# Two-layer transformer trunk with modulation, two gated attention branches and an MLP

A Trainium2 kernel in Tile, and a series of changes to it. Each change is traced through the code, then its result is given.

The kernel runs two layers over 512 tokens held as four tiles of 128 rows, and splits fp32 operands into float32r high and low parts so that `mm3` makes each of its products from three matmuls. `ada` reduces a row block of `ada_w` against `cbc` into one column of `modT[l]`; `affine` and `grow` later read those columns as norm scales and residual gates. A slot loop interleaves the qkv products, their rotation and transposes (`post1`, `post2`, `turn`, `kl`), the stages of both attention branches and the gate products. After it come the gate and branch projections, `w_out`, and an MLP in eight groups of four blocks. Tile's tracked dependencies order the data, pools with tags bound the live tiles, and the `Ordered` wrappers can chain each engine's instructions in code order.

## The inputs

The reference program's inputs, by name, type and shape:

~~~text
x: float32 [1, 512, 1024]
c: float32 [1, 1024]
positions: int32 [1, 512]
ada_w: float32 [2, 1024, 6144]
ada_b: float32 [2, 6144]
norm_mix_g: float32 [2, 1024]
norm_mlp_g: float32 [2, 1024]
w_in: float32 [2, 1024, 7424]
qk_gain_a: float32 [2, 2, 64]
lambda_a: float32 [2, 4, 64]
subln_g_a: float32 [2, 128]
qk_gain_b: float32 [2, 2, 64]
w_branch_a: float32 [2, 1024, 1024]
w_branch_b: float32 [2, 256, 1024]
gate_bias: float32 [2, 2048]
w_out: float32 [2, 1024, 1024]
w_mlp_up: float32 [2, 1024, 4096]
w_mlp_down: float32 [2, 4096, 1024]
~~~

## The kernel

This version passes the check below. Parts that the changes do not touch are left out, as marked.

~~~python
import math
from contextlib import ExitStack
import numpy as np
import concourse.bass as bass
import concourse.tile as tile
from concourse import mybir
from concourse._compat import with_exitstack
F32 = mybir.dt.float32
R32 = mybir.dt.float32r
BF = mybir.dt.bfloat16
I32 = mybir.dt.int32
AF = mybir.ActivationFunctionType
OP = mybir.AluOpType
AX = mybir.AxisListType
DEPTH = 2
D = 1024
NT = 4
KT = 8
HEADS = 8
NFF = 32
FCH = 4
EPS = 1e-6
NEG = -1e30
ROT = 16
THETA = 500000.0
NB_Q = 14
def _pi_parts():
    two_pi = 2.0 * math.pi
    c1 = round(two_pi * 2.0 ** 8) / 2.0 ** 8
    c2 = round((two_pi - c1) * 2.0 ** 19) / 2.0 ** 19
    c3 = two_pi - c1 - c2
    return c1, c2, c3
@with_exitstack
def trunk(ctx, tc, x, c, pos, cols, rows, ada_w, w_qkv, w_gate, w_ba, w_bb, w_out, w_up, w_down, out):
    nc = tc.nc
    pool = lambda name, bufs=1, space=bass.MemoryType.SB: ctx.enter_context(
        tc.tile_pool(name=name, bufs=bufs, space=space))
    PS = bass.MemoryType.PSUM
# ... lines 39 to 52 left out
    def nosync(after, before):
        tc.add_manual_dep(after.ins, before.ins.name,
                          mybir.DependencyInfo(mybir.DependencyClass.NoSync,
                                               mybir.DependencyReason.DATA), reason="order")
    small = lambda shape, name: smallp.tile(shape, F32, name=name, tag="s")
# ... lines 58 to 60 left out
        def __init__(self, eng):
            self.eng, self.last = eng, None
        def __getattr__(self, name):
            f = getattr(self.eng, name)
            def call(*a, **k):
                ins = f(*a, **k)
                if ordered["on"] and self.last is not None:
                    nosync(ins, self.last)
                self.last = ins
                return ins
            return call
    T_, V_, S_, G_ = Ordered(nc.tensor), Ordered(nc.vector), Ordered(nc.scalar), Ordered(nc.gpsimd)
    E_ = Ordered(nc.sync)
    matmul = T_.matmul
    transpose = T_.transpose
    big = lambda shape, dt, name: bigp.tile(shape, dt, name=name, tag="big")
    turns = [0]
    def acc(wide=True):
        turns[0] += 1
        if wide and turns[0] % 5 >= 2:
            return ssp.tile([128, 512], F32, name="acc", tag="s")
        return accp.tile([128, 512], F32, name="acc", tag="acc")
    tps = lambda: tpp.tile([128, 4, 128], F32, name="tp", tag="tp")
    cbc = consts.tile([128, D], F32, name="cbc")
    crow = rawp.tile([128, D], F32, name="crow", tag="raw")[0:1]
    E_.dma_start(crow, c)
    post = consts.tile([128, NT], I32, name="post")
    nc.scalar.dma_start(post, pos)
    colt = consts.tile([128, DEPTH, 81], F32, name="colt")
    nc.scalar.dma_start(colt, cols)
    gains = consts.tile([128, DEPTH, 2, 2, 64], F32, name="gains")
# ... lines 92 to 94 left out
    modT = [consts.tile([128, 48], F32, name=f"modT{l}") for l in range(DEPTH)]
    sg = consts.tile([128, DEPTH], F32, name="sg")
    nlam = consts.tile([128, DEPTH], F32, name="nlam")
    ii = sp.tile([128, 128], F32, name="ii", tag="y")
    G_.iota(ii, pattern=[[-1, 128]], base=0, channel_multiplier=1, allow_small_or_imprecise_dtypes=True)
    identr = consts.tile([128, 128], R32, name="identr")
    V_.tensor_scalar(identr, ii, 0.0, None, op0=OP.is_equal)
    ident = identr.bitcast(F32)
    ones = sp.tile([1, 128], F32, name="ones", tag="y")
    V_.memset(ones, 1.0)
    half_neg = consts.tile([128, 8], F32, name="half_neg")
    V_.memset(half_neg, -0.5)
    sqs = [consts.tile([128, 4, 65], F32, name=f"sq{i}") for i in range(2)]
# ... lines 108 to 111 left out
    def load_x(t, src):
        xt = big([128, D], F32, "xt")
        E_.dma_start(xt, src[t])
        return xt
    def ada(l, j, far=False, pool_=False):
        raw = big([128, D], F32, "raw") if far else rawp.tile([128, D], F32, name="raw", tag="raw")
        E_.dma_start(raw, ada_w[l, j])
        m, bias = modT[l][:, j:j + 1], adab[l][:, j:j + 1]
        def add():
            S_.activation(raw, raw, AF.Copy, accum_out=m)
            V_.tensor_add(m, m, bias)
        if pool_:
            G_.tensor_mul(raw, raw, cbc)
            return add
        else:
            ins = V_.tensor_tensor_reduce(raw, raw, cbc, 1.0, bias, OP.mult, OP.add, m)
            if floor[0] is not None:
                nosync(ins, floor[0])
    lam_init = [0.8 - 0.6 * math.exp(-0.3 * l) for l in range(DEPTH)]
    def lambdas():
        lamt = sp.tile([128, DEPTH, 2, 2, 64], F32, name="lamt", tag="f512", bufs=6)
        E_.dma_start(lamt, bass.AP(tensor=rows.tensor, offset=rows.offset + 512, ap=[[0, 128], [1, 512]]))
        for l in range(DEPTH):
            d2 = small([128, 2], "d2")
            lj = sp.tile([128, 2, 64], F32, name="lj", tag="y")
# ... lines 137 to 144 left out
    sn = consts.tile([128, NT, 8], F32, name="sn")
    cs = consts.tile([128, NT, 8], F32, name="cs")
    nsn = consts.tile([128, NT, 8], F32, name="nsn")
    def angles():
# ... lines 149 to 151 left out
        kt4 = sp.tile([128, 4, NT, 8], F32, name="kt4", tag="y")
# ... lines 153 to 167 left out
        def sines():
            S_.activation(sn, ang, AF.Sin)
            S_.activation(cs, kk, AF.Sin)
            V_.tensor_scalar(nsn, sn, -1.0, None, op0=OP.mult)
        return sines
    GT = consts.tile([128, NT, 4, 64], F32, name="GT")
    ST = consts.tile([128, NT, 2, 4, 16], F32, name="ST")
# ... lines 175 to 190 left out
    mask0 = consts.tile([128, 7, 128], BF, name="mask0")
    mask12 = consts.tile([128, 2, 128], BF, name="mask12")
    def masks():
        ii = sp.tile([128, 128], F32, name="ii", tag="y")
        G_.iota(ii, pattern=[[-1, 128]], base=0, channel_multiplier=1, allow_small_or_imprecise_dtypes=True)
        mf = pp.tile([128, 7, 128], F32, name="mf", tag="p")
# ... lines 197 to 207 left out
    def split_w(src, n=1024, scale=None, eng=None, spare=False):
        raw = rawp.tile([128, 1024], F32, name="raw", tag="raw")
        E_.dma_start(raw[:, :n], src)
        if spare:
            hi, lo = (big([128, 1024], R32, n_) for n_ in ("wh", "wl"))
        else:
            hi, lo = (wp.tile([128, 1024], R32, name=n_, tag=n_) for n_ in ("wh", "wl"))
        if scale is None:
            S_.activation(hi[:, :n], raw[:, :n], AF.Copy)
            (eng or V_).tensor_sub(lo[:, :n], raw[:, :n], hi[:, :n].bitcast(F32))
        else:
            S_.activation(hi[:, :n], raw[:, :n], AF.Copy, scale=scale)
            V_.scalar_tensor_tensor(lo[:, :n], raw[:, :n], scale, hi[:, :n].bitcast(F32),
                                           op0=OP.mult, op1=OP.subtract)
        return hi, lo
    def mm3(o, sh, sl, mh, ml, start, stop):
        matmul(o, sh, mh, start=start, stop=False)
        matmul(o, sh, ml, start=False, stop=False)
        matmul(o, sl, mh, start=False, stop=stop)
    def rsq(o, ms):
        G_.tensor_scalar(ms[:, 0:1], ms[:, 0:1], ms[:, 1:2], EPS, op0=OP.add, op1=OP.add)
        G_.tensor_tensor(o, ms[:, 0:1], half_neg[:, :1], op=OP.pow)
    def square(xt, ms, hf):
        junk = sp.tile([128, 512], BF, name="junk", tag="f512", bufs=6)
        S_.activation(junk, xt[:, 512 * hf:512 * hf + 512], AF.Square, scale=1.0 / 32.0, accum_out=ms[:, hf:hf + 1])
    def norm(l, m, t, xt, ms, aT, pairs):
        st = {}
        def scale():
            st["rs"] = small([128, 1], "rs")
            square(xt, ms, 1)
            rsq(st["rs"], ms)
        def scaled():
            st["n"] = big([128, D], F32, "n")
            V_.tensor_scalar(st["n"], xt, st["rs"], None, op0=OP.mult)
        def turn(qs=range(2)):
# ... lines 243 to 245 left out
            for q in qs:
# ... lines 247 to 249 left out
                h32 = sp.tile([128, 4, 128], F32, name="h32", tag="f512", bufs=6)
# ... lines 251 to 255 left out
                for i in range(2):
                    hi, lo = pairs[2 * q + i]
                    V_.tensor_sub(lo[:, :, cols_], h32[:, 2 * i:2 * i + 2], hi[:, :, cols_].bitcast(F32))
        return scale, scaled, turn
    def order(on):
        ordered["on"] = on
        if on:
            for e in (T_, V_, S_, G_, E_):
                e.last = None
        else:
            floor[0] = V_.last
    def affine(l, m):
        aT = small([128, KT], "aT")
        sc = modT[l][:, 24 * m + 8:24 * m + 16]
        V_.scalar_tensor_tensor(aT, sc, 1.0, gnorm[l, m], op0=OP.add, op1=OP.mult)
        return aT
    def grow(l, m):
        g = pp.tile([128, D], F32, name="grow", tag="p")
        before = T_.last
        for q in range(2):
            tp = tps()
            for k in range(4):
                j = 24 * m + 16 + 4 * q + k
                ins = transpose(tp[:, k], modT[l][:, j:j + 1].to_broadcast([128, 128]), ident)
                if before is not None:
                    nosync(ins, before)
            S_.activation(g[:, 512 * q:512 * q + 512], tp.rearrange("p a b -> p (a b)"), AF.Copy)
        return g
    def qkv(l, p, ab, hT):
        w, kv, sts = [], [], []
        def outer(kt):
            if kt == 0:
                begin()
                for t in range(NT):
                    pool_, tag = ((ssp, "s"), (ssp, "s"), (ssp, "s"), (pvp, "pv"))[t]
                    sts[t]["ps"] = pool_.tile([128, 512], F32, name="acc", tag=tag)
            wh, wl = w[kt // 2]
            cw = slice(384 * (kt % 2), 384 * (kt % 2) + 384)
            for t in range(NT):
                tk = slice(128 * t, 128 * t + 128)
                mm3(sts[t]["ps"][:, :384], hT[kt][0][:, tk], hT[kt][1][:, tk], wh[:, cw], wl[:, cw],
                    kt == 0, kt == KT - 1)
        def load(i, spare=False):
            w.append(split_w(w_qkv[l, p, i], 768, spare=spare))
        def begin():
            kv.extend([big([128, 2, 512], R32, "q2"), big([128, 2, 512], R32, "k2"),
                       halfp.tile([128, 512], R32, name="kl", tag="half"),
                       halfp.tile([128, NT, 128], F32, name="v", tag="half")])
        def slot(t):
            st = {}
            sts.append(st)
            tk = slice(128 * t, 128 * t + 128)
            def part(k0, k1, f=None):
                if k0 == 0:
                    if t == 0:
                        begin()
                    st["ps"] = acc(4 * p + t in WIDE[l])
                for kt in range(k0, k1):
                    wh, wl = w[kt // 2]
                    cw = slice(384 * (kt % 2), 384 * (kt % 2) + 384)
                    mm3(st["ps"][:, :384], hT[kt][0][:, tk], hT[kt][1][:, tk], wh[:, cw], wl[:, cw],
                        kt == 0, kt == KT - 1)
                if k1 == KT and f is not None:
                    f(st["ps"][:, 384:512])
            def post1():
                ps, v = st["ps"], kv[3]
                ps4 = ps[:, :256].rearrange("p (a d) -> p a d", d=64)
                sq = sqs[sqn[0] % 2]
                sqn[0] += 1
                S_.activation(sq[:, :, :64], ps4, AF.Square, scale=0.125)
                S_.activation(v[:, t], ps[:, 256:384], AF.Copy)
                ms = small([128, 4], "ms4")
                rs = small([128, 4], "rs4")
                V_.reduce_sum(ms, sq, axis=AX.X)
                G_.tensor_tensor(rs, ms, half_neg[:, :4], op=OP.pow)
                y = st["y"] = sp.tile([128, 4, 64], F32, name="y", tag="y")
                g = GT[:, t, 2 * ab:2 * ab + 2][:, :, None].to_broadcast([128, 2, 2, 64])
                V_.tensor_mul(y.rearrange("p (a b) d -> p a b d", b=2),
                              ps4.rearrange("p (a b) d -> p a b d", b=2), g)
                sw = sp.tile([128, 4, 2, 8], F32, name="sw")
                V_.tensor_mul(sw, ps4[:, :, :16].rearrange("p a (h d) -> p a h d", h=2)[:, :, ::-1],
                              ST[:, t, ab].rearrange("p a (h d) -> p a h d", h=2))
                V_.tensor_add(y[:, :, :16], y[:, :, :16], sw.rearrange("p a h d -> p a (h d)"))
                G_.tensor_mul(y, y, rs[:, :, None].to_broadcast([128, 4, 64]))
            def post2():
                y = st["y"]
                T = sp.tile([128, 12, 64], R32, name="T", tag="T", bufs=3)
                S_.activation(T[:, 0:10:3], y, AF.Copy)
                V_.tensor_copy(T[:, 5:9:3], y[:, 2:4])
                V_.tensor_sub(T[:, 1:3], y[:, 0:2], T[:, 0:4:3].bitcast(F32))
                V_.tensor_sub(T[:, 10:12], y[:, 2:4], T[:, 6:10:3].bitcast(F32))
                st["T"] = T.rearrange("p a d -> p (a d)")
            def turn():
                q2, k2, kl, _ = kv
                T = st["T"]
                tp = tps()
                for i, a in enumerate((0, 128, 320, 512)):
                    transpose(tp[:, i].bitcast(R32), T[:, a:a + 128], identr)
                S_.activation(q2[:, :, tk], tp[:, 0:2], AF.Copy)
                S_.activation(k2[:, :, tk], tp[:, 2:4], AF.Copy)
            def turn_kl(o):
                transpose(o.bitcast(R32), st["T"][:, 640:768], identr)
                V_.tensor_copy(kv[2][:, tk], o)
            return {"bank": lambda: st["ps"],
                    "parts": [lambda f: part(0, 3), lambda f: part(3, 6), lambda f: part(6, 8, f)],
                    "turn": turn, "kl": turn_kl, "post1": post1, "post2": post2}
        return {"kv": kv, "load": load, "outer": outer, "slots": [slot(t) for t in range(NT)]}
    last_exp = [None]
    def scores(o, c, qt, kv, ks):
        q2, k2, kl, _ = kv
        matmul(o, q2[:, c, qt], k2[:, c, ks], start=True, stop=False)
        r = slice(64 * c, 64 * c + 64)
        matmul(o, q2[r, c, qt], kl[r, ks], start=False, stop=True)
    def to_T(src, dst):
        tp = tps()
        for t in range(NT):
            transpose(tp[:, t], src[:, t], ident)
        tpf = tp.rearrange("p a b -> p (a b)")
        S_.activation(dst[:, 0], tpf, AF.Copy)
        V_.tensor_sub(dst[:, 1], tpf, dst[:, 0].bitcast(F32))
    def att_a(l, kv, oaT):
        st = {}
        def begin():
            st["pv"] = pvp.tile([128, NT, 128], F32, name="pv", tag="pv")
            st["r"] = small([128, NT, 2], "r0")
        def tile_(t):
            u = {}
            qt = slice(128 * t, 128 * t + 128)
            def score():
                if t == 0:
                    begin()
                nm = small([128, 2], "nm")
                p = u["p"] = pp.tile([128, 2, 512], F32, name="p", tag="p")
                sm = u["sm"] = small([128, 2], "sm")
                ss = [ssp.tile([128, 512], F32, name="s", tag="s") for _ in range(2)]
                for cc in range(2):
                    scores(ss[cc], cc, qt, kv, slice(0, 512))
                    V_.reduce_max(nm[:, cc:cc + 1], ss[cc], axis=AX.X, negate=True)
                    last_exp[0] = S_.activation(p[:, cc], ss[cc], AF.Exp, bias=nm[:, cc:cc + 1],
                                                accum_out=sm[:, cc:cc + 1])
            def mix():
                p, sm, r2 = u["p"], u["sm"], st["r"][:, t]
                V_.reciprocal(r2, sm)
                rho = small([128, 1], "rho")
                V_.scalar_tensor_tensor(rho, sm[:, 0:1], nlam[:, l:l + 1], r2[:, 1:2], op0=OP.mult, op1=OP.mult)
                V_.scalar_tensor_tensor(p[:, 0], p[:, 1], rho, p[:, 0], op0=OP.mult, op1=OP.add)
            def turn():
                tp = tps()
                for k in range(4):
                    transpose(tp[:, k], u["p"][:, 0, 128 * k:128 * k + 128], ident)
                u["wT"] = sp.tile([128, 4, 128], F32, name="wT", tag="f512", bufs=6)
                S_.activation(u["wT"], tp, AF.Copy)
            def value():
                for k in range(4):
                    matmul(st["pv"][:, t], u["wT"][:, k], kv[3][:, k], start=k == 0, stop=k == 3)
            def leave():
                pv = st["pv"]
                if t == 0:
                    st["so"] = small([128, NT], "so")
                    st["o"] = sp.tile([128, NT, 128], F32, name="o", tag="f512", bufs=6)
                o = st["o"]
                S_.activation(o[:, t], pv[:, t], AF.Square, scale=st["r"][:, t, 0:1],
                              accum_out=st["so"][:, t:t + 1])
                S_.activation(o[:, t], pv[:, t], AF.Copy)
                if t == NT - 1:
                    after()
            return {"score": (0, score), "mix": (0, mix), "turn": (2, turn), "value": (2, value),
                    "leave": (3, leave)} | ({"out": (4, lambda: to_T(st["o"], oaT))} if t == NT - 1 else {})
        def after():
            r0, so, o = st["r"][:, :, 0], st["so"], st["o"]
            G_.tensor_scalar(so, so, 1.0 / 128.0, EPS, op0=OP.mult, op1=OP.add)
            f = small([128, NT], "f")
            G_.tensor_tensor(f, so, half_neg[:, :NT], op=OP.pow)
            G_.tensor_mul(f, f, r0)
            G_.tensor_mul(o, o, f[:, :, None].to_broadcast([128, NT, 128]))
        return [tile_(t) for t in range(NT)]
    def att_b(kvs, obT):
        st = {}
        def begin():
            st["pv"] = pvp.tile([128, NT, 2, 64], F32, name="pvb", tag="pv")
            st["sum"] = small([128, NT, 2], "sall")
        def tile_(t, hd):
            u = {}
            qt = slice(128 * t, 128 * t + 128)
            hc = slice(64 * hd, 64 * hd + 64)
            def score():
                if t == 0 and hd == 0:
                    begin()
                s0 = ssp.tile([128, 512], F32, name="s0", tag="s")
                s1 = ssp.tile([128, 512], F32, name="s1", tag="s")
                scores(s0, hd, qt, kvs[0], slice(0, 512))
                for g in (1, 2):
                    scores(s1[:, 128 * g - 128:128 * g], hd, qt, kvs[g], qt)
                e = u["e"] = pp.tile([128, 6, 128], F32, name="e", tag="p")
# ... lines 450 to 460 left out
            def turn():
                u["wT"] = []
                for a, n in ((0, 4), (4, 2)):
                    tp = tps()
                    for k in range(n):
                        transpose(tp[:, k], u["e"][:, a + k], ident)
                    wt = sp.tile([128, 4, 128], F32, name="wT", tag="f512", bufs=6)
                    S_.activation(wt[:, :n], tp[:, :n], AF.Copy)
                    u["wT"].append(wt)
            def value():
                pv = st["pv"]
                for k in range(4):
                    matmul(pv[:, t, hd], u["wT"][0][:, k], kvs[0][3][:, k, hc], start=k == 0, stop=False)
                for g in (1, 2):
                    matmul(pv[:, t, hd], u["wT"][1][:, g - 1], kvs[g][3][:, t, hc],
                           start=False, stop=g == 2)
            return {"score": (0, score), "turn": (1, turn), "value": (1, value)} | (
                {"leave": (2, after), "out": (3, lambda: to_T(st["o"], obT))}
                if t == NT - 1 and hd == 1 else {})
        def after():
            rb = small([128, NT, 2], "rb")
            V_.reciprocal(rb, st["sum"])
            o = st["o"] = sp.tile([128, NT, 128], F32, name="ob", tag="f512", bufs=6)
            V_.tensor_mul(o.rearrange("p t (a d) -> p t a d", a=2), st["pv"],
                                 rb[:, :, :, None].to_broadcast([128, NT, 2, 64]))
        return [tile_(t, hd) for t in range(NT) for hd in range(2)]
    def proj_T(w, kts, srcT, o=None):
        ps = acc() if o is None else o
        for i, kt in enumerate(kts):
            wh, wl, c0 = w[i]
            cw = slice(c0, c0 + 128)
            mm3(ps, wh[:, cw], wl[:, cw], srcT[kt][:, 0], srcT[kt][:, 1], i == 0, i == len(kts) - 1)
        return ps
    HI = V_
    NRAW = 3
    SPILL = 2
    POOLED = (2,5)
    spilled = dram.tile([KT, 2, 128, 512], F32, name="spilled")
    EARLY = 3
    LAG = 2
    STRIDE = 2
    WIDE = ([*range(18, 25)], [*range(13), *range(18, 25)])
    POST = 90
    TURN = 18
    FIRST = 0
    AHEAD = 4
    def halves(hT):
        pairs = [[big([128, 2, 512], R32, "hT") for _ in range(2)] for _ in range(KT // 2)]
        hT.extend((pairs[kt // 2][0][:, kt % 2], pairs[kt // 2][1][:, kt % 2]) for kt in range(KT))
        return pairs
    def prepare(l):
        hT = []
        return hT, [qkv(l, p, int(p < 6), hT) for p in range(NB_Q)]
    def first_norm():
        nT = [big([128, 2, 512], F32, "nT") for _ in range(4)]
        rs, ns = {}, {}
        def scale(t):
            ms = small([128, 2], "ms")
            rs[t] = small([128, 1], "rs")
            if t < 2:
                for hf in range(2):
                    square(xr[t], ms, hf)
                rsq(rs[t], ms)
            else:
                junk = pp.tile([128, D], F32, name="junk", tag="p")
                V_.tensor_tensor_reduce(junk, xr[t], xr[t], 1.0 / D, EPS, OP.mult, OP.add, ms[:, 0:1])
                G_.tensor_tensor(rs[t], ms[:, 0:1], half_neg[:, :1], op=OP.pow)
        def scaled(t):
            ns[t] = pp.tile([128, D], F32, name="n", tag="p")
            V_.tensor_scalar(ns[t], xr[t], rs[t], None, op0=OP.mult)
        def turn(t):
            for q in range(2):
                tp = tps()
                for k in range(4):
                    transpose(tp[:, k], ns[t][:, (4 * q + k) * 128:(4 * q + k + 1) * 128], ident)
                for i in range(2):
                    S_.activation(nT[2 * q + i][:, :, 128 * t:128 * t + 128], tp[:, 2 * i:2 * i + 2], AF.Copy)
        return nT, scale, scaled, turn
    def first_products(nT, turn, hT, pieces, gslots):
        aT = small([128, KT], "aT")
        gdone = [0] * len(gslots)
        def scales(kt):
            ada(0, 8 + kt, True)
        def rest(kt):
            add = ada(0, kt, True, kt in POOLED)
            if kt % 2 == 0:
                pieces[0]["load"](kt // 2)
            if add is not None:
                add()
# ... lines 550 to 552 left out
        for kt in range(KT):
            V_.scalar_tensor_tensor(aT[:, kt:kt + 1], modT[0][:, 8 + kt:9 + kt], 1.0,
                                    gnorm[0, 0][:, kt:kt + 1], op0=OP.add, op1=OP.mult)
            h32 = sp.tile([128, 512], F32, name="h32", tag="f512", bufs=6)
            S_.activation(h32, nT[kt // 2][:, kt % 2], AF.Identity, scale=aT[:, kt:kt + 1],
                          bias=modT[0][:, kt:kt + 1])
            S_.activation(hT[kt][0], h32, AF.Copy)
            if kt + 1 < KT:
                scales(kt + 1)
            V_.tensor_sub(hT[kt][1], h32, hT[kt][0].bitcast(F32))
            if kt < len(gslots):
                gslots[kt]["load"](True)
            if kt + 1 < KT:
                rest(kt + 1)
# ... lines 567 to 583 left out
    def silu(q):
        tp = tps().rearrange("p a b -> p (a b)")
        matmul(tp, ones, crow[:, 512 * q:512 * q + 512], start=True, stop=True)
        S_.activation(cbc[:, 512 * q:512 * q + 512], tp, AF.Silu)
# ... lines 588 to 602 left out
    for l in range(DEPTH):
# ... lines 604 to 613 left out
        def gate_slot(j, i):
            st = {}
            def load(spare=False):
                st["w"] = split_w(w_gate[l, 8 * i + j], spare=spare)
            def outer(k0, k1):
                if k0 == 0:
                    pool_, tag = ((tpp, "tp"), (accp, "acc"))[i]
                    st["ps"] = pool_.tile([128, 512], F32, name="acc", tag=tag)
                wh, wl = st["w"]
                for kt in range(k0, k1):
                    cw = slice(128 * kt, 128 * kt + 128)
                    mm3(st["ps"], wh[:, cw], wl[:, cw], hT[kt][0], hT[kt][1], kt == 0, kt == KT - 1)
            def spill():
                raw = sp.tile([128, 512], F32, name="graw", tag="f512", bufs=6)
                S_.activation(raw, st["ps"], AF.Copy)
                E_.dma_start(spilled[j, i], raw)
            def fetch():
                if i == 0:
                    gates[j] = [halfp.tile([128, 512], F32, name="gate", tag="half") for _ in range(2)]
                E_.dma_start(gates[j][i], spilled[j, i])
                st["src"] = gates[j][i]
                sigmoid()
            def part(k0, k1):
                if k0 == 0:
                    if i == 0:
                        gates[j] = [halfp.tile([128, 512], F32, name="gate", tag="half") for _ in range(2)]
                    if "w" not in st:
                        load()
                    st["ps"] = acc(j >= NRAW)
                wh, wl = st["w"]
                for kt in range(k0, k1):
                    cw = slice(128 * kt, 128 * kt + 128)
                    mm3(st["ps"], wh[:, cw], wl[:, cw], hT[kt][0], hT[kt][1], kt == 0, kt == KT - 1)
                if k1 == KT:
                    src = st["ps"]
                    if j < NRAW:
                        S_.activation(gates[j][i], src, AF.Copy)
                        src = gates[j][i]
                    st["src"] = src
                    if j >= NRAW:
                        sigmoid()
            def sigmoid():
                ins = S_.activation(gates[j][i], st["src"], AF.Sigmoid,
                                           bias=gb[l][:, 8 * i + j:8 * i + j + 1])
                nosync(ins, last_exp[0])
            return {"parts": [lambda f: part(0, 3), lambda f: part(3, 6), lambda f: part(6, 8)],
                    "sigmoid": sigmoid, "load": load, "outer": outer, "spill": spill, "fetch": fetch}
        done = 0
        if l == 0:
            done = NT
            spill_slots = {(j, i): gate_slot(j, i) for j in range(KT - SPILL, KT) for i in range(2)}
            first_products(nT, first_turn, hT, pieces, list(spill_slots.values()))
        oaT = [big([128, 2, 512], R32, "oaT") for _ in range(HEADS)]
# ... lines 667 to 674 left out
        for hf in range(2):
            kvs = [pieces[3 * hf + g]["kv"] for g in range(3)]
            for k, tl in enumerate(att_b(kvs, obT[hf])):
                tiles.append((12 + LAG + 12 * hf + k // 2, k % 2, tl))
        for h in range(HEADS):
            for k, tl in enumerate(att_a(l, pieces[6 + h]["kv"], oaT[h])):
                tiles.append((28 + LAG + 4 * h + k, 0, tl))
        for at, side, tl in tiles:
            for name, (d, stage) in tl.items():
                due.setdefault((at + d, side, name), []).append(stage)
        nq = 4 * NB_Q
        loads = {}
        for p in range(1 + (l == 0), NB_Q):
            for i, (ds, at) in enumerate(((-3, 0), (-1, 1), (-1, 2), (-1, 3))):
                loads.setdefault((4 * p + ds, at), []).append(lambda p=p, i=i: pieces[p]["load"](i))
        for k in range(nq, len(slots)):
            loads.setdefault((k - 1, 1), []).append(slots[k]["load"])
        mods = {k: 16 + i for i, k in enumerate(range(56, 62, 1))}
        MODS = len(mods)
        post1_at, post2_at, turn_at = {}, {}, {}
        for k in range(nq):
            at = k + 1 if k >= done else STRIDE * k + done + FIRST
            post1_at.setdefault((at, k < done), []).append(slots[k])
            post2_at.setdefault((at + (k < done), k < done), []).append(slots[k])
            if k < TURN:
                turn_at.setdefault((at + 2 + (k < done), False), []).append(slots[k])
            else:
                turn_at.setdefault((at + 1, True), []).append(slots[k])
        for k in range(done, max(len(slots), max(x[0] for x in due) + 1)):
            def run(*names):
                for side, n in names:
                    for f in due.get((k, side, n), []):
                        f()
            def load(at):
                for f in loads.get((k, at), []):
                    f()
            if l > 0 and k in early:
                early[k]()
            parts = slots[k]["parts"] if k < len(slots) else [lambda f: None] * 3
            for sl in turn_at.get((k, False), []):
                sl["turn"]()
                sl["kl"]((sl if sl in slots[:done] else slots[k - 1])["bank"]()[:, 384:512])
            for sl in post2_at.get((k, True), []):
                sl["post2"]()
            for sl in post1_at.get((k, False), []):
                sl["post1"]()
            run((0, "leave"), (1, "leave"))
            load(0)
            parts[0](None)
            run((0, "turn"), (0, "score"))
            load(1)
            run((0, "mix"))
            if k >= POST:
                for sl in post2_at.get((k, False), []):
                    sl["post2"]()
            parts[1](None)
            run((1, "turn"), (1, "score"))
            due_t = turn_at.get((k, True), [])
            for sl in due_t:
                sl["turn"]()
            load(2)
            parts[2](due_t[0]["kl"] if due_t and k < nq else None)
            if k >= nq:
                for sl in due_t:
                    sl["kl"](tps()[:, 0])
            for sl in post1_at.get((k, True), []):
                sl["post1"]()
            load(3)
            if k < POST:
                for sl in post2_at.get((k, False), []):
                    sl["post2"]()
            if l == 0 and k in mods:
                ada(0, mods[k])
            run((0, "value"), (1, "value"), (0, "out"), (1, "out"))
        order(False)
        for g in gslots:
            g["sigmoid"]()
        x1 = {}
        zT = []
        wb = None
        for j in range(KT):
            for jj in range(NRAW if j == 0 else j + AHEAD, min(j + 1 + AHEAD, KT)):
                for i in range(2):
                    if l == 0 and (jj, i) in spill_slots:
                        spill_slots[jj, i]["fetch"]()
                        continue
                    for f in gate_slot(jj, i)["parts"]:
                        f(None)
            if l == 0:
                for i in range(MODS + 16 + j, 40, KT):
                    ada(0, i)
            gt = gates[j]
            wh, wl = split_w(w_ba[l, j], scale=sg[:, l:l + 1])
            psa = proj_T([(wh, wl, 128 * k) for k in range(KT)], range(KT), oaT)
            if j % 4 == 0:
                wb = split_w(w_bb[l, j // 4])
            psb = proj_T([(wb[0], wb[1], 256 * (j % 4) + 128 * k) for k in range(2)], range(2), obT)
            za = sp.tile([128, 512], F32, name="za", tag="f512", bufs=6)
            zb = sp.tile([128, 512], F32, name="zb", tag="f512", bufs=6)
            V_.tensor_mul(za, psa, gt[0])
            V_.tensor_mul(zb, psb, gt[1])
            G_.tensor_add(za, za, zb)
            z = big([128, 2, 512], R32, "zT")
            S_.activation(z[:, 0], za, AF.Copy)
            V_.tensor_sub(z[:, 1], za, z[:, 0].bitcast(F32))
            zT.append(z)
        if l + 1 < DEPTH:
            tables(l + 1)
        gm = grow(l, 0)
# ... lines 784 to 787 left out
        for cc in range(2):
            w = [split_w(w_out[l, cc, i], spare=cc == 1 and i == 0) for i in range(4)]
            if cc == 1:
                norms = []
                aT = affine(l, 1)
                order(True)
            cs_ = slice(512 * cc, 512 * cc + 512)
            for t in range(NT):
                if cc == 0:
                    x1[t] = load_x(t, xsrc)
                ps = acc()
                tk = slice(128 * t, 128 * t + 128)
                for kt in range(KT):
                    wh, wl = w[kt // 2]
                    cw = slice(512 * (kt % 2), 512 * (kt % 2) + 512)
                    mm3(ps, zT[kt][:, 0, tk], zT[kt][:, 1, tk], wh[:, cw], wl[:, cw], kt == 0, kt == KT - 1)
                d = sp.tile([128, 512], F32, name="d", tag="f512", bufs=6)
                V_.tensor_mul(d, ps, gm[:, cs_])
                V_.tensor_add(x1[t][:, cs_], x1[t][:, cs_], d)
                if cc == 0:
                    ms[t] = msp.tile([128, 2], F32, name="ms2", tag="ms")
                    square(x1[t], ms[t], 0)
                else:
                    norms.append(norm(l, 1, t, x1[t], ms[t], aT, pF))
                    if t > 0:
                        norms[t - 1][2]([0])
                    norms[t][0]()
                    if t > 0:
                        norms[t - 1][2]([1])
                    norms[t][1]()
                    if t > 0:
                        up[t - 1] = [split_w(w_up[l, t - 1])]
        def up_part(j, lo, hi):
            if j not in up:
                up[j] = [split_w(w_up[l, j])]
            if lo == 0:
                up[j].append(acc())
            (wh, wl), ps = up[j]
            hs = slice(lo, hi)
            for kt in range(KT):
                kc = slice(128 * kt, 128 * kt + 128)
                mm3(ps[:, hs], wh[:, kc], wl[:, kc], hF[kt][0][:, hs], hF[kt][1][:, hs], kt == 0, kt == KT - 1)
            return ps
        for j in range(EARLY):
            up_part(j, 0, 256)
            if j == 1:
                norms[3][2]()
        order(False)
        if l + 1 < DEPTH:
            x2d = dram.tile([NT, 128, D], F32, name=f"x2d{l}")
        for fc in range(NFF // FCH):
            uT = []
            last = fc == NFF // FCH - 1
            for f in range(FCH):
                j = fc * FCH + f
                ps = up_part(j, 256, 512) if j < EARLY else up_part(j, 0, 512)
                r = sp.tile([128, 512], F32, name="r", tag="f512", bufs=6)
                q = sp.tile([128, 512], F32, name="q", tag="f512", bufs=6)
                u = big([128, 2, 512], R32, "uT")
                S_.activation(r, ps, AF.Relu)
                V_.scalar_tensor_tensor(q, ps, 0.0, r, op0=OP.max, op1=OP.mult)
                S_.activation(u[:, 0], q, AF.Copy)
                V_.tensor_sub(u[:, 1], q, u[:, 0].bitcast(F32))
                uT.append(u)
                if l == 0 and fc == 0:
                    for i in range(2):
                        ada(0, 40 + 2 * f + i)
            if fc == 0:
                gf = grow(l, 1)
            if last and l + 1 < DEPTH:
                nxt = prepare(l + 1)
                for i in range(2):
                    nxt[1][0]["load"](i, True)
            for cc in range(2):
                w = [split_w(w_down[l, fc, cc, i]) for i in range(2)]
                cs_ = slice(512 * cc, 512 * cc + 512)
                if last and l + 1 < DEPTH and cc == 0:
                    nxt[1][0]["load"](2)
                ahead = last and cc == 1 and l + 1 < DEPTH
                if ahead:
                    pairs = halves(nxt[0])
                    aT = affine(l + 1, 0)
                    norms = []
                    order(True)
                    nxt[1][0]["load"](3)
                for t in range(NT):
                    ps = acc()
                    tk = slice(128 * t, 128 * t + 128)
                    for f in range(FCH):
                        wh, wl = w[f // 2]
                        cw = slice(512 * (f % 2), 512 * (f % 2) + 512)
                        mm3(ps, uT[f][:, 0, tk], uT[f][:, 1, tk], wh[:, cw], wl[:, cw], f == 0, f == FCH - 1)
                    d = sp.tile([128, 512], F32, name="d", tag="f512", bufs=6)
                    V_.tensor_mul(d, ps, gf[:, cs_])
                    (V_ if last else G_).tensor_add(x1[t][:, cs_], x1[t][:, cs_], d)
                    if last and l == DEPTH - 1:
                        E_.dma_start(out[t, :, cs_], x1[t][:, cs_])
                    if last and l + 1 < DEPTH and cc == 0:
                        ms[t] = msp.tile([128, 2], F32, name="ms2", tag="ms")
                        square(x1[t], ms[t], 0)
                    if ahead:
                        norms.append(norm(l + 1, 0, t, x1[t], ms[t], aT, pairs))
                        if t > 1:
                            norms[t - 2][2]([0])
                        norms[t][0]()
                        E_.dma_start(x2d[t], x1[t])
                        if t > 0:
                            norms[t - 1][1]()
                        if t > 1:
                            norms[t - 2][2]([1])
                if ahead:
                    norms[3][1]()
                    early = {1 + i: norms[2 + i][2] for i in range(2)}
            if l + 1 < DEPTH and not last:
                for i in range(8 if fc < 6 else 0):
                    ada(l + 1, fc * 8 + i)
_ORDER = ["x", "c", "pos", "cols", "rows", "ada_w", "w_qkv", "w_gate", "w_ba", "w_bb", "w_out", "w_up",
          "w_down"]
def _layout(i):
    C = np.ascontiguousarray
    a = {}
    a["x"] = C(np.asarray(i["x"])[0].reshape(128, NT, D).transpose(1, 0, 2))
    a["c"] = C(i["c"])
    a["pos"] = C(np.asarray(i["positions"])[0].reshape(128, NT))
    a["ada_w"] = C(np.asarray(i["ada_w"]).transpose(0, 2, 1)).reshape(DEPTH, 48, 128, D)
    per_col = lambda n, k: np.asarray(i[n]).reshape(DEPTH, k, 128).transpose(2, 0, 1)
    a["cols"] = C(np.concatenate([per_col("ada_b", 48), per_col("norm_mix_g", 8), per_col("norm_mlp_g", 8),
                                  per_col("gate_bias", 16), per_col("subln_g_a", 1)], axis=2))
    a["rows"] = C(np.concatenate([
        np.stack([np.asarray(i["qk_gain_a"]), np.asarray(i["qk_gain_b"])], axis=1).ravel(),
        np.asarray(i["lambda_a"]).ravel()]))
    w = np.asarray(i["w_in"]).reshape(DEPTH, 4, 2, 128, -1)
    starts = [[o + 256 * g + 128 * hf for o in (3072, 3840, 4608)] for hf in range(2) for g in range(3)]
    starts += [[o + 128 * h for o in (0, 1024, 2048)] for h in range(HEADS)]
    pieces = []
    for st in starts:
        pc = np.concatenate([w[..., s:s + 128] for s in st], axis=-1)
        pieces.append(pc.transpose(0, 1, 3, 2, 4).reshape(DEPTH, 4, 128, 768))
    a["w_qkv"] = C(np.stack(pieces, axis=1))
    def stationary(m):
        dd, k, n = m.shape
        return C(m.reshape(dd, k // 128, 128, n // 128, 128).transpose(0, 3, 2, 1, 4)).reshape(
            dd, n // 128, 128, k)
    def moving(m):
        dd, k, n = m.shape
        return C(m.reshape(dd, k // 256, 2, 128, n // 512, 512).transpose(0, 4, 1, 3, 2, 5)).reshape(
            dd, n // 512, k // 256, 128, 1024)
    a["w_gate"] = stationary(np.asarray(i["w_in"])[:, :, 5376:])
    a["w_ba"] = stationary(np.asarray(i["w_branch_a"]))
    a["w_bb"] = C(stationary(np.asarray(i["w_branch_b"])).reshape(DEPTH, 2, 4, 128, 256)
                  .transpose(0, 1, 3, 2, 4)).reshape(DEPTH, 2, 128, 1024)
    a["w_out"] = moving(np.asarray(i["w_out"]))
    a["w_up"] = stationary(np.asarray(i["w_mlp_up"]))
    wd = moving(np.asarray(i["w_mlp_down"]))
    nf = NFF // FCH
    a["w_down"] = C(wd.reshape(DEPTH, 2, nf, FCH // 2, 128, 1024).transpose(0, 2, 1, 3, 4, 5))
    return a
def kernel(**inputs):
    import concourse.bacc as bacc
    from concourse.bass_utils import run_bass_kernel_spmd
    a = _layout(inputs)
    nc = bacc.Bacc("TRN2", target_bir_lowering=False, num_devices=1, dynamic_dma_scratch_size=1024)
    arrays, args = {}, []
    for name in _ORDER:
        arrays[f"in_{name}"] = a[name]
        args.append(nc.dram_tensor(f"in_{name}", a[name].shape, mybir.dt.from_np(a[name].dtype),
                                   kind="ExternalInput").ap())
    args.append(nc.dram_tensor("out_x", (NT, 128, D), F32, kind="ExternalOutput").ap())
# ... lines 956 to 961 left out
~~~

## The check

Each version is built for the chip and then run in the instruction-level simulator with its race detector on. The run must end, and the outputs must be finite and agree with the reference within bounds. A version can fail by a data race (a PSUM bank conflict among them), a semaphore race, a deadlock, NaN or inf, wrong values, a read of memory that it has not written, or a refusal by the build. The simulator fills memory that was never written with NaN and refuses most reads of bytes that still belong to an earlier tile. Tile gives a tile its slot at its first write; tiles of one tag take their slots in the order in which the code first writes them, while other ready work may be reordered; a deadlock over slots is found when the kernel is built.

## Change 1, to the kernel above

~~~diff
--- before.py
+++ after.py
@@ -494,7 +494,7 @@
     HI = V_
     NRAW = 3
     SPILL = 2
-    POOLED = (2,5)
+    POOLED = (2, 5)
     spilled = dram.tile([KT, 2, 128, 512], F32, name="spilled")
     EARLY = 3
     LAG = 2
@@ -689,7 +689,7 @@
                 loads.setdefault((4 * p + ds, at), []).append(lambda p=p, i=i: pieces[p]["load"](i))
         for k in range(nq, len(slots)):
             loads.setdefault((k - 1, 1), []).append(slots[k]["load"])
-        mods = {k: 16 + i for i, k in enumerate(range(56, 62, 1))}
+        mods = {k: 16 + i for i, k in enumerate(range(54, 62))}
         MODS = len(mods)
         post1_at, post2_at, turn_at = {}, {}, {}
         for k in range(nq):
@@ -761,7 +761,7 @@
                     for f in gate_slot(jj, i)["parts"]:
                         f(None)
             if l == 0:
-                for i in range(MODS + 16 + j, 40, KT):
+                for i in range(MODS + 16 + j, 48, KT):
                     ada(0, i)
             gt = gates[j]
             wh, wl = split_w(w_ba[l, j], scale=sg[:, l:l + 1])
@@ -849,9 +849,6 @@
                 S_.activation(u[:, 0], q, AF.Copy)
                 V_.tensor_sub(u[:, 1], q, u[:, 0].bitcast(F32))
                 uT.append(u)
-                if l == 0 and fc == 0:
-                    for i in range(2):
-                        ada(0, 40 + 2 * f + i)
             if fc == 0:
                 gf = grow(l, 1)
             if last and l + 1 < DEPTH:
@@ -860,7 +857,6 @@
                     nxt[1][0]["load"](i, True)
             for cc in range(2):
                 w = [split_w(w_down[l, fc, cc, i]) for i in range(2)]
-                cs_ = slice(512 * cc, 512 * cc + 512)
                 if last and l + 1 < DEPTH and cc == 0:
                     nxt[1][0]["load"](2)
                 ahead = last and cc == 1 and l + 1 < DEPTH
@@ -871,17 +867,20 @@
                     order(True)
                     nxt[1][0]["load"](3)
                 for t in range(NT):
-                    ps = acc()
                     tk = slice(128 * t, 128 * t + 128)
-                    for f in range(FCH):
-                        wh, wl = w[f // 2]
-                        cw = slice(512 * (f % 2), 512 * (f % 2) + 512)
-                        mm3(ps, uT[f][:, 0, tk], uT[f][:, 1, tk], wh[:, cw], wl[:, cw], f == 0, f == FCH - 1)
                     d = sp.tile([128, 512], F32, name="d", tag="f512", bufs=6)
-                    V_.tensor_mul(d, ps, gf[:, cs_])
-                    (V_ if last else G_).tensor_add(x1[t][:, cs_], x1[t][:, cs_], d)
-                    if last and l == DEPTH - 1:
-                        E_.dma_start(out[t, :, cs_], x1[t][:, cs_])
+                    final = last and l == DEPTH - 1 and cc == 1 and t == NT - 1
+                    for lo, hi in ((0, 256), (256, 512)) if final else ((0, 512),):
+                        ps = acc()[:, lo:hi]
+                        for f in range(FCH):
+                            wh, wl = w[f // 2]
+                            cw = slice(512 * (f % 2) + lo, 512 * (f % 2) + hi)
+                            mm3(ps, uT[f][:, 0, tk], uT[f][:, 1, tk], wh[:, cw], wl[:, cw], f == 0, f == FCH - 1)
+                        xs = slice(512 * cc + lo, 512 * cc + hi)
+                        V_.tensor_mul(d[:, lo:hi], ps, gf[:, xs])
+                        (V_ if last else G_).tensor_add(x1[t][:, xs], x1[t][:, xs], d[:, lo:hi])
+                        if last and l == DEPTH - 1:
+                            E_.dma_start(out[t, :, xs], x1[t][:, xs])
                     if last and l + 1 < DEPTH and cc == 0:
                         ms[t] = msp.tile([128, 2], F32, name="ms2", tag="ms")
                         square(x1[t], ms[t], 0)
~~~

The change computes the layer-0 modulation columns 16 to 47 in slots 54 to 61 and the gate loop, and runs the very last w_down tile as two column halves, with xs replacing cs_. Two things are to be checked: whether ada writes every modT[0] column before affine(l, 1), grow(l, 0) and grow(l, 1) read it, and whether ps, d, gf, x1 and out use matching columns in each half.

`mods` now has eight entries, slots 54 to 61 with columns 16 to 23, and `MODS` is 8. The slot loop reaches all of them: the last `"out"` stage of `att_a` is due at 61 + 4 = 65. In the gate loop `range(MODS + 16 + j, 48, KT)` gives 24+j, 32+j and 40+j, so j = 0 to 7 covers 24 to 47, each once. `grow(l, 0)` reads 16 to 23, `affine(l, 1)` reads 32 to 39, and `grow(l, 1)` reads 40 to 47. All three calls stand behind the gate loop in the code, so every column they read has its writer in front.

Outside the last tile the inner loop has the single pair (0, 512), and `xs` equals the old `cs_`. For `final`, `cw` picks columns lo to hi of the weight block, and `ps`, `d[:, lo:hi]`, `gf[:, xs]`, `x1[t][:, xs]` and `out[t, :, xs]` are all 256 wide at the same offset. Each half takes its own `acc()` tile of 512 fp32, one bank. The Trainium skill's PSUM page confines the clearing of written-bits to that bank, so neither half disturbs the other.

Verdict: it passes the check.

Result: the version passed the check.

## Change 2, to the kernel above

~~~diff
--- before.py
+++ after.py
@@ -494,7 +494,7 @@
     HI = V_
     NRAW = 3
     SPILL = 2
-    POOLED = (2,5)
+    POOLED = (2, 5)
     spilled = dram.tile([KT, 2, 128, 512], F32, name="spilled")
     EARLY = 3
     LAG = 2
@@ -689,7 +689,7 @@
                 loads.setdefault((4 * p + ds, at), []).append(lambda p=p, i=i: pieces[p]["load"](i))
         for k in range(nq, len(slots)):
             loads.setdefault((k - 1, 1), []).append(slots[k]["load"])
-        mods = {k: 16 + i for i, k in enumerate(range(56, 62, 1))}
+        mods = {k: 16 + i for i, k in enumerate(range(54, 62))}
         MODS = len(mods)
         post1_at, post2_at, turn_at = {}, {}, {}
         for k in range(nq):
@@ -761,7 +761,7 @@
                     for f in gate_slot(jj, i)["parts"]:
                         f(None)
             if l == 0:
-                for i in range(MODS + 16 + j, 40, KT):
+                for i in range(MODS + 16 + j, 48, KT):
                     ada(0, i)
             gt = gates[j]
             wh, wl = split_w(w_ba[l, j], scale=sg[:, l:l + 1])
@@ -849,9 +849,6 @@
                 S_.activation(u[:, 0], q, AF.Copy)
                 V_.tensor_sub(u[:, 1], q, u[:, 0].bitcast(F32))
                 uT.append(u)
-                if l == 0 and fc == 0:
-                    for i in range(2):
-                        ada(0, 40 + 2 * f + i)
             if fc == 0:
                 gf = grow(l, 1)
             if last and l + 1 < DEPTH:
@@ -860,7 +857,6 @@
                     nxt[1][0]["load"](i, True)
             for cc in range(2):
                 w = [split_w(w_down[l, fc, cc, i]) for i in range(2)]
-                cs_ = slice(512 * cc, 512 * cc + 512)
                 if last and l + 1 < DEPTH and cc == 0:
                     nxt[1][0]["load"](2)
                 ahead = last and cc == 1 and l + 1 < DEPTH
~~~

The change moves the layer-0 ada calls for columns 40 to 47 from the MLP loop to the gate loop, starts mods at slot 54, and deletes the cs_ assignment in the w_down loop. Two things are to be checked: whether ada writes all modT[0] columns before grow(l, 1) reads them, and whether cs_ selects the current cc's columns of gf, x1 and out.

`mods` covers slots 54 to 61 with columns 16 to 23, and `range(MODS + 16 + j, 48, KT)` with `MODS` = 8 covers 24 to 47 over the eight values of j. `grow(l, 1)` reads 40 to 47 behind that loop, so the first place holds without the deleted MLP calls.

The w_down loop still uses `gf[:, cs_]`, `x1[t][:, cs_]` and `out[t, :, cs_]`. The remaining assignment in `trunk` is the one in the `w_out` loop, `cs_ = slice(512 * cc, 512 * cc + 512)`, whose last pass has cc = 1. The name is bound, so Python raises nothing, and it stays `slice(512, 1024)` through both w_down passes of every fc.

In the last group of layer 1, cc = 0 and cc = 1 both send `out[t, :, 512:1024]`. No transfer touches columns 0 to 511 of any row, half the output, and the simulator leaves them NaN from element (0, 0, 0) on. A second fault lies in columns 512 to 1023: they also collect the products meant for the first half. The comparison is already NaN from the unwritten half. On a chip that half would hold leftovers, also wrong.

Verdict: it produces NaN or inf.

Result: the version produced NaN or inf.

~~~text
output 0 (1, 512, 1024): relative error nan (under 2e-2 is asked for); farthest at (0, 0, 0): nan for -28.853561401367188; 262144 of 524288 elements are not finite
~~~

## Change 3, to the kernel above

~~~diff
--- before.py
+++ after.py
@@ -309,7 +309,7 @@
                 if k0 == 0:
                     if t == 0:
                         begin()
-                    st["ps"] = acc(4 * p + t in WIDE[l])
+                    st["ps"] = acc(False)
                 for kt in range(k0, k1):
                     wh, wl = w[kt // 2]
                     cw = slice(384 * (kt % 2), 384 * (kt % 2) + 384)
@@ -499,9 +499,7 @@
     EARLY = 3
     LAG = 2
     STRIDE = 2
-    WIDE = ([*range(18, 25)], [*range(13), *range(18, 25)])
-    POST = 90
-    TURN = 18
+    TURN = 28
     FIRST = 0
     AHEAD = 4
     def halves(hT):
@@ -724,9 +722,8 @@
             run((0, "turn"), (0, "score"))
             load(1)
             run((0, "mix"))
-            if k >= POST:
-                for sl in post2_at.get((k, False), []):
-                    sl["post2"]()
+            for sl in post2_at.get((k, False), []):
+                sl["post2"]()
             parts[1](None)
             run((1, "turn"), (1, "score"))
             due_t = turn_at.get((k, True), [])
@@ -740,9 +737,6 @@
             for sl in post1_at.get((k, True), []):
                 sl["post1"]()
             load(3)
-            if k < POST:
-                for sl in post2_at.get((k, False), []):
-                    sl["post2"]()
             if l == 0 and k in mods:
                 ada(0, mods[k])
             run((0, "value"), (1, "value"), (0, "out"), (1, "out"))
@@ -869,7 +863,6 @@
                     aT = affine(l + 1, 0)
                     norms = []
                     order(True)
-                    nxt[1][0]["load"](3)
                 for t in range(NT):
                     ps = acc()
                     tk = slice(128 * t, 128 * t + 128)
@@ -896,8 +889,9 @@
                         if t > 1:
                             norms[t - 2][2]([1])
                 if ahead:
+                    nxt[1][0]["load"](3)
                     norms[3][1]()
-                    early = {1 + i: norms[2 + i][2] for i in range(2)}
+                    early = {i: norms[2 + i][2] for i in range(2)}
             if l + 1 < DEPTH and not last:
                 for i in range(8 if fc < 6 else 0):
                     ada(l + 1, fc * 8 + i)
~~~

The change takes every qkv accumulator of `part` from accp, raises TURN to 28, always runs post2 before parts[1], moves load(3) behind the token loop, and starts early at slot 0. Two things are to be checked: whether turn and kl fill q2, k2 and kl ahead of each score that reads them, and whether the three T buffers suffice for the new order of post2 and turn.

A slot s from `done` on is turned at (s+3, False) when s < 28 and at (s+2, True) otherwise; layer 0's first four turn at 7, 9, 11 and 13. `att_b` scores from slot 14 read pieces 0 to 2, whose last slot, 11, turns at the head of slot 14. Scores from 26 read slots 12 to 23; slot 23 turns at the head of 26. Head h of `att_a` scores from 30+4h and ends on slot 27+4h: slot 27 turns at the head of 30, later heads one slot earlier. `kl` accompanies each turn, and the head of a slot precedes `run((0, "turn"), (0, "score"))`, so every score follows its writers.

A `T` lives from `post2` at s+1 to the turn. For s < 28 the head of slot k frees slot k-3, then `post2` adds k-1, leaving two live. Layer 0's early slots add one at a time, at 2s+5 until 2s+7, so three live is the peak. From 28 on it is two.

The `kl` that writes slot k-1's bank and that slot's `post1` precede `parts[0]` of k, so the `accp` bank comes free, and `part` asks `ssp` for no bank while layer 0's first slots hold theirs. `nxt[1][0]["load"](3)` is still the piece's fourth load, so `w[3]` is there before slot 0's `parts[2]`. `early` turns tokens 2 and 3 at slots 0 and 1, ahead of slots 2 and 3.

Verdict: it passes the check.

Result: the version passed the check.
